# Layer-1 and final RMS normalisation: square, mean, root and scale steps spread over the tick schedule of ScalarE and VectorE, with the second token block's base tick moved

A Trainium2 kernel in raw Bass, reviewed for correctness before it was run.

## The reference

~~~python
import math
import jax, jax.numpy as jnp
from jax import lax
import numpy as np
D_MODEL = 1024
BATCH = 1
SEQ = 256
DEPTH = 2
N_MIXERS = 2
N_GLA_LAYERS = (DEPTH + 1) // 2
N_DIFF_LAYERS = DEPTH // 2
RMS_EPS = 1e-6
GLA_HEADS = 4
GLA_DK = D_MODEL // 2 // GLA_HEADS
GLA_DV = D_MODEL // GLA_HEADS
GLA_GATE_RANK = 16
GLA_TAU = 16.0
GLA_CHUNK = 64
GLA_QK = GLA_HEADS * GLA_DK
GLA_V = GLA_HEADS * GLA_DV
GLA_IN = 2 * GLA_QK + 2 * GLA_V + GLA_GATE_RANK
DIFF_HEADS = D_MODEL // 128
DIFF_DH = 64
DIFF_DV = 2 * DIFF_DH
DIFF_QK = 2 * DIFF_HEADS * DIFF_DH
DIFF_VW = DIFF_HEADS * DIFF_DV
DIFF_IN = 2 * DIFF_QK + DIFF_VW
ROPE_DIMS = DIFF_DH // 4
ROPE_THETA = 500000.0
Q_BLOCK = 128
PEER_HEADS = 8
PEER_NKEYS = 128
PEER_N_EXPERTS = PEER_NKEYS * PEER_NKEYS
PEER_DKEY = 128
PEER_TOPK = 16
PEER_TOKEN_BLOCK = 128
kernel_name = "hybrid_gla_diffattn_peer"
def rmsnorm(x, g):
    xf = x.astype(jnp.float32)
    y = xf * lax.rsqrt(jnp.mean(xf * xf, axis=-1, keepdims=True) + RMS_EPS)
    return (y * g.astype(jnp.float32)).astype(x.dtype)
def gla_mixer(h, w_in, w_gate_up, b_gate, g_norm, w_out):
    B, S, _ = h.shape
    nC = S // GLA_CHUNK
    proj = h @ w_in
    q, k, v, r, glr = jnp.split(
        proj, [GLA_QK, 2 * GLA_QK, 2 * GLA_QK + GLA_V, 2 * GLA_QK + 2 * GLA_V], axis=-1)
    glog = jax.nn.log_sigmoid((glr @ w_gate_up + b_gate).astype(jnp.float32)) / GLA_TAU
    def heads(t, d):
        return t.reshape(B, nC, GLA_CHUNK, GLA_HEADS, d).transpose(0, 3, 1, 2, 4)
    q = heads(q, GLA_DK) * (GLA_DK ** -0.5)
    k = heads(k, GLA_DK)
    v = heads(v, GLA_DV)
    cum = jnp.cumsum(heads(glog, GLA_DK), axis=3)
    last = cum[:, :, :, -1:, :]
    mid = cum[:, :, :, GLA_CHUNK // 2 - 1:GLA_CHUNK // 2, :]
    a = jnp.einsum('bhncd,bhnjd->bhncj', q * jnp.exp(cum - mid), k * jnp.exp(mid - cum))
    causal = jnp.tril(jnp.ones((GLA_CHUNK, GLA_CHUNK), dtype=bool))
    a = jnp.where(causal, a, 0.0)
    o_intra = jnp.einsum('bhncj,bhnjv->bhncv', a, v)
    kv = jnp.einsum('bhncd,bhncv->nbhdv', k * jnp.exp(last - cum), v)
    chunk_decay = jnp.exp(last[:, :, :, 0, :]).transpose(2, 0, 1, 3)
    def step(state, inp):
        dec, kv_c = inp
        return dec[..., None] * state + kv_c, state
    init = jnp.zeros((B, GLA_HEADS, GLA_DK, GLA_DV), kv.dtype)
    _, states = lax.scan(step, init, (chunk_decay, kv))
    o_inter = jnp.einsum('bhncd,nbhdv->bhncv', q * jnp.exp(cum), states)
    o = (o_intra + o_inter).transpose(0, 2, 3, 1, 4).reshape(B, S, GLA_HEADS, GLA_DV)
    o = rmsnorm(o, g_norm).reshape(B, S, GLA_V) * jax.nn.silu(r.astype(jnp.float32))
    return o.astype(h.dtype) @ w_out
def rope_partial(t, cos, sin):
    half = ROPE_DIMS // 2
    x1, x2, rest = t[..., :half], t[..., half:ROPE_DIMS], t[..., ROPE_DIMS:]
    return jnp.concatenate([x1 * cos - x2 * sin, x2 * cos + x1 * sin, rest], axis=-1).astype(t.dtype)
def diff_mixer(h, positions, w_in, lq1, lk1, lq2, lk2, g_norm, w_out, lambda_init):
    B, S, _ = h.shape
    nQ = S // Q_BLOCK
    proj = h @ w_in
    q, k, v = jnp.split(proj, [DIFF_QK, 2 * DIFF_QK], axis=-1)
    q = q.reshape(B, S, 2 * DIFF_HEADS, DIFF_DH)
    k = k.reshape(B, S, 2 * DIFF_HEADS, DIFF_DH)
    v = v.reshape(B, S, DIFF_HEADS, DIFF_DV)
    inv_freq = ROPE_THETA ** (-jnp.arange(0, ROPE_DIMS, 2, dtype=jnp.float32) / ROPE_DIMS)
    ang = positions.astype(jnp.float32)[..., None] * inv_freq
    cos, sin = jnp.cos(ang)[:, :, None, :], jnp.sin(ang)[:, :, None, :]
    q = rope_partial(q, cos, sin) * (DIFF_DH ** -0.5)
    k = rope_partial(k, cos, sin)
    q = q.reshape(B, S, DIFF_HEADS, 2, DIFF_DH)
    k = k.reshape(B, S, DIFF_HEADS, 2, DIFF_DH)
    lam = (jnp.exp(jnp.sum(lq1.astype(jnp.float32) * lk1.astype(jnp.float32)))
           - jnp.exp(jnp.sum(lq2.astype(jnp.float32) * lk2.astype(jnp.float32)))
           + lambda_init)
    qb = q.reshape(B, nQ, Q_BLOCK, DIFF_HEADS, 2, DIFF_DH).transpose(1, 0, 2, 3, 4, 5)
    key_idx = jnp.arange(S)
    def block(args):
        q_blk, i = args
        s = jnp.einsum('bqhmd,bkhmd->bhmqk', q_blk, k).astype(jnp.float32)
        q_idx = i * Q_BLOCK + jnp.arange(Q_BLOCK)
        mask = key_idx[None, :] <= q_idx[:, None]
        p = jax.nn.softmax(jnp.where(mask, s, -jnp.inf), axis=-1)
        attn = p[:, :, 0] - lam * p[:, :, 1]
        return jnp.einsum('bhqk,bkhv->bqhv', attn.astype(v.dtype), v)
    o = lax.map(block, (qb, jnp.arange(nQ)))
    o = o.transpose(1, 0, 2, 3, 4).reshape(B, S, DIFF_HEADS, DIFF_DV)
    o = rmsnorm(o, g_norm) * (1.0 - lambda_init)
    return o.reshape(B, S, DIFF_VW) @ w_out
def peer(h, w_query, sub_keys, expert_u, expert_v):
    B, S, D = h.shape
    tokens = h.reshape(-1, PEER_TOKEN_BLOCK, D)
    def block(x_blk):
        T = x_blk.shape[0]
        qry = (x_blk @ w_query).reshape(T, PEER_HEADS, 2, PEER_DKEY)
        scores = jnp.einsum('thpd,hpnd->thpn', qry, sub_keys).astype(jnp.float32)
        top_s, top_i = lax.top_k(scores, PEER_TOPK)
        cand_s = top_s[:, :, 0, :, None] + top_s[:, :, 1, None, :]
        cand_i = top_i[:, :, 0, :, None] * PEER_NKEYS + top_i[:, :, 1, None, :]
        cand_s = cand_s.reshape(T, PEER_HEADS, PEER_TOPK * PEER_TOPK)
        cand_i = cand_i.reshape(T, PEER_HEADS, PEER_TOPK * PEER_TOPK)
        best_s, best_pos = lax.top_k(cand_s, PEER_TOPK)
        idx = jnp.take_along_axis(cand_i, best_pos, axis=-1)
        gate = jax.nn.softmax(best_s, axis=-1)
        u = expert_u[idx]
        act = jax.nn.gelu(jnp.einsum('thkd,td->thk', u, x_blk), approximate=False)
        vsel = expert_v[idx]
        return jnp.einsum('thk,thkd->td', (gate * act).astype(vsel.dtype), vsel)
    return lax.map(block, tokens).reshape(B, S, D)
def setup_inputs(seed: int = 0) -> dict:
    key = jax.random.key(seed)
    ks = jax.random.split(key, 24)
    f32 = jnp.float32
    D = D_MODEL
    def nrm(k, shape, scale):
        return jax.random.normal(k, shape, f32) * scale
    x = jax.random.normal(ks[0], (BATCH, SEQ, D), f32)
    positions = jnp.broadcast_to(jnp.arange(SEQ, dtype=jnp.int32)[None, :], (BATCH, SEQ))
    return {
        "x": x,
        "positions": positions,
        "norm_mix": 1.0 + nrm(ks[1], (DEPTH, D), 0.02),
        "norm_ffn": 1.0 + nrm(ks[2], (DEPTH, D), 0.02),
        "norm_final": 1.0 + nrm(ks[3], (D,), 0.02),
        "gla_w_in": nrm(ks[4], (N_GLA_LAYERS, D, GLA_IN), D ** -0.5),
        "gla_w_gate_up": nrm(ks[5], (N_GLA_LAYERS, GLA_GATE_RANK, GLA_QK), GLA_GATE_RANK ** -0.5),
        "gla_b_gate": nrm(ks[6], (N_GLA_LAYERS, GLA_QK), 0.1),
        "gla_norm": 1.0 + nrm(ks[7], (N_GLA_LAYERS, GLA_HEADS, GLA_DV), 0.02),
        "gla_w_out": nrm(ks[8], (N_GLA_LAYERS, GLA_V, D), GLA_V ** -0.5),
        "diff_w_in": nrm(ks[9], (N_DIFF_LAYERS, D, DIFF_IN), D ** -0.5),
        "diff_lambda_q1": nrm(ks[10], (N_DIFF_LAYERS, DIFF_DH), 0.1),
        "diff_lambda_k1": nrm(ks[11], (N_DIFF_LAYERS, DIFF_DH), 0.1),
        "diff_lambda_q2": nrm(ks[12], (N_DIFF_LAYERS, DIFF_DH), 0.1),
        "diff_lambda_k2": nrm(ks[13], (N_DIFF_LAYERS, DIFF_DH), 0.1),
        "diff_norm": 1.0 + nrm(ks[14], (N_DIFF_LAYERS, DIFF_HEADS, DIFF_DV), 0.02),
        "diff_w_out": nrm(ks[15], (N_DIFF_LAYERS, DIFF_VW, D), DIFF_VW ** -0.5),
        "peer_w_query": nrm(ks[16], (DEPTH, D, PEER_HEADS * 2 * PEER_DKEY), D ** -0.5),
        "peer_sub_keys": nrm(ks[17], (DEPTH, PEER_HEADS, 2, PEER_NKEYS, PEER_DKEY), PEER_DKEY ** -0.5),
        "peer_u": nrm(ks[18], (DEPTH, PEER_N_EXPERTS, D), D ** -0.5),
        "peer_v": nrm(ks[19], (DEPTH, PEER_N_EXPERTS, D), PEER_HEADS ** -0.5),
    }
def reference(x, positions, norm_mix, norm_ffn, norm_final,
              gla_w_in, gla_w_gate_up, gla_b_gate, gla_norm, gla_w_out,
              diff_w_in, diff_lambda_q1, diff_lambda_k1, diff_lambda_q2, diff_lambda_k2,
              diff_norm, diff_w_out,
              peer_w_query, peer_sub_keys, peer_u, peer_v):
    h = x
    for i in range(DEPTH):
        hn = rmsnorm(h, norm_mix[i])
        j = i // N_MIXERS
        if i % N_MIXERS == 0:
            mix = gla_mixer(hn, gla_w_in[j], gla_w_gate_up[j], gla_b_gate[j],
                            gla_norm[j], gla_w_out[j])
        else:
            lambda_init = 0.8 - 0.6 * math.exp(-0.3 * i)
            mix = diff_mixer(hn, positions, diff_w_in[j], diff_lambda_q1[j], diff_lambda_k1[j],
                             diff_lambda_q2[j], diff_lambda_k2[j], diff_norm[j], diff_w_out[j],
                             lambda_init)
        h = h + mix.astype(h.dtype)
        ff = peer(rmsnorm(h, norm_ffn[i]), peer_w_query[i], peer_sub_keys[i], peer_u[i], peer_v[i])
        h = h + ff.astype(h.dtype)
    return rmsnorm(h, norm_final)
_drawn_inputs = setup_inputs
def setup_inputs(seed=0):
    import zlib
    import numpy as np
    out = dict(_drawn_inputs(seed))
    spreads = {}
    factors = {'norm_final': 3.006, 'diff_lambda_q1': 6.422, 'diff_norm': 3.406}
    for name, (base, spread) in spreads.items():
        noise = np.random.default_rng([zlib.crc32(name.encode()), seed]).standard_normal(out[name].shape)
        drawn = base * np.exp(spread * noise) if base else spread * noise
        out[name] = __import__('jax').numpy.asarray(drawn.astype(out[name].dtype))
    for name, factor in factors.items():
        out[name] = (out[name] * factor).astype(out[name].dtype)
    return out
~~~

## The kernel before

This version passed the check below.

Parts that the change does not touch are left out, as marked.

~~~python
import math
from contextlib import ExitStack
import numpy as np
import concourse.bass as bass
from concourse import mybir
P = 128
D = 1024
KD = D // P
SEQ = 256
NT = SEQ // P
EPS = 1e-6
NEG = -3.0e38
BANK = 512
GH, GDK, GDV, GCH, GRANK, GTAU = 4, 128, 256, 64, 16, 16.0
NCH = SEQ // GCH
DH, DDH, DDV = 8, 64, 128
ROPE, THETA = 16, 500000.0
PH, NK, TOPK = 8, 128, 16
HP = 2 * PH
SLOTS = PH * TOPK
PICKS = NT * SLOTS
NEXP = NK * NK
DIAGS = 8
LIST = 2 * TOPK
LISTS = SLOTS // LIST
TILES = 2 * NT
ROWS = TILES * SLOTS
FILL_NS = 1000
START = (0, 128, 256, 384)
BASE = (134, 262)
FINAL = 434
LANDED = 4
APART = 2
AHEAD = 7
TICKS = ROWS + LANDED + 4
IN_T, IN_STEP, TURN = 5, 0.65, 1.5
HEAD = 3
IN_END = [IN_T + KD * IN_STEP * (b + 1) + (TURN if b > 3 else 0) for b in range(6)]
ATT_T = IN_END[5] + TURN
NORM_O = ATT_T + (DH + 1) * HEAD + 1
OUT_T = NORM_O + 3
OUT_END = [OUT_T + 1 + KD * IN_STEP * (b + 1) for b in range(2)]
FFN_T = OUT_END[1] + 1
Q_T, Q_STEP = FFN_T + 4.5, 0.3
Q_END = [Q_T + 4 * KD * Q_STEP * (b + 1) for b in range(4)]
SEARCH_T, PAIR_T = Q_END[0] + 3, 16
SEARCH = [0, 17, 34, 52, 66, 84, 100, 112] + [t + SEARCH_T + PAIR_T * b for t in BASE for b in range(LISTS)]
SEARCH[10], SEARCH[11] = BASE[1] + 2, BASE[1] + IN_END[1] + 2
GATE_LAG, SETTLE_FIRST = 4, 5
FIVE_T = 13
ADD_T, HN2_T = (8, 13), 15
QUERY_T, QUERY_TICKS = {1: 11, 2: 20, 3: 28, 4: 42, 5: 57, 6: 74, 7: 90}, 14
TURN2_T = 24
EARLY_T = 6
O_BANK = (6, 2)
UNITS = (("q", 0), ("q", 1), ("k", 0), ("k", 1), ("v", 0), ("v", 1), ("r", 0), ("r", 1), ("v", 2), ("out", 0),
         ("out", 1), ("query", 0), ("v", 3), ("scores", 0), ("r", 2), ("r", 3), ("out", 2), ("out", 3), ("query", 1), ("scores", 1), ("query", 2),
         ("query", 3), ("scores", 2), ("query", 4), ("scores", 3), ("query", 5), ("scores", 4),
         ("query", 6), ("scores", 5), ("query", 7), ("scores", 6), ("scores", 7))
def query_ticks(n):
    return 4 if n <= 2 else QUERY_TICKS
def needed_at(n):
    return START[n // LISTS] + n % LISTS * LIST
SUM_LAG = 2
SUM_T = [n + LANDED + SUM_LAG for n in range(ROWS)]
WBLK = KD * 512
A_Q, A_K, A_V, A_R, A_HX, A_KEYT = 24576, 25600, 26624, 28672, 28672, 30720
A_WQ = 8192
A_AT, A_ST, A_KN = (2560, 0), (3072, 512, 1536), 4096
A_QRY, A_SC = 2560, (3072, 3584, 0, 512)
A_HN, A_CAND, A_EQ = 26624, 28672, 29184
A_FIRST = (28928, 29440)
L_GG, L_TS, L_TI, L_TIF, L_BS, L_BP, L_PAF, L_IJ, L_SM, L_END = 0, 256, 320, 384, 448, 480, 512, 576, 640, 644
L_PA = L_TI
A_HALF = (0, 2048, 16384, 18432)
A_DV, A_KT, A_KEYT1, A_FINAL = 26624, 28672, 30720, 30720
HALVES = 24
KEPT = {4: 24576, 5: 22528, 6: "work3", 7: 8192, 8: 4096}
RING = [n for n in range(NT * HALVES) if n % HALVES not in KEPT]
# ... lines 80 to 86 left out
ROW = 2 * D
FIRST = ("spare", 8192, 10240, 6144, 24576, 4096)
EARLY = ("spare", 8192, "work0", "work1", 10240, 6144, 24576, 4096, "work2", "work3")
LATE = ("raw0", "raw1", 12288, 14336, 20480, 10240, 6144, "spare")
# ... lines 91 to 104 left out
HOME, TURNS, BEFORE = homes()
ADDED = [0, 1] + [n for n in range(22, 80, 6)]
SUMMED = [n for n in range(ROWS) if n not in ADDED]
# ... lines 108 to 111 left out
def trunk_kernel(nc, x, x_t, gains_t, positions, norm_ffn, norm_final,
# ... lines 113 to 117 left out
    ALU, ACT, AX = mybir.AluOpType, mybir.ActivationFunctionType, mybir.AxisListType
    ctx = ExitStack()
    with ctx:
        def sb(name, shape, dt=f32):
            return ctx.enter_context(nc.sbuf_tensor(name, shape, dt))
        sems = {}
        def S(name):
            if name not in sems:
                sems[name] = ctx.enter_context(nc.semaphore(name))
# ... lines 127 to 147 left out
        bank_all = ctx.enter_context(nc.psum_tensor("banks", [P, 8 * BANK], f32))
# ... lines 149 to 156 left out
        G_MIX, G_GLA, G_DIFF, G_BG, G_FFN, G_FINAL = 0, 16, 24, 32, 36, 52
        ST_SS, ST_V, ST_Y, ST_T, ST_DEC, ST_Y0 = 0, 8, 16, 24, 32, 64
        words = hnT[:].rearrange("p m k t -> p (m k t)")
        dots, weights, places = (words[:, k * PICKS:(k + 1) * PICKS] for k in range(3))
# ... lines 161 to 170 left out
        X_HX, X_T, X_Q, X_K, X_QT, X_S, X_P, X_KEPT = range(8)
        X_TMP, X_ATT, X_O, X_SQ, X_QRY, X_SC, X_CAND, X_EQ = X_HX, X_HX, X_Q, X_K, X_Q, X_QT, X_P, X_HX
# ... lines 173 to 318 left out
        def _(pe):
# ... lines 320 to 527 left out
            def diff(m, t):
                def scores(n):
                    hh = n % DH
                    if n % DH:
                        pe.wait_ge(S("s_evicted"), n)
                    for half in range(2):
# ... lines 534 to 548 left out
                def outputs(n):
                    hh = n % DH
                    pe.wait_ge(S("attnT_ready"), n + 1)
                    for kt in range(m + 1):
                        last = nc.tensor.matmul(bank_all[:, 4 * BANK + hh * P:4 * BANK + (hh + 1) * P],
                                                x1(X_ATT, 512 + n % 2 * 256 + kt * P, P),
                                                ar(A_DV + kt * D + hh * DDV, DDV),
                                                start=(kt == 0), stop=(kt == m))
                    last.then_inc(S("diff_o_done"), 1)
                first = m * DH
                for k in range(DH + 2):
                    at(t + HEAD * k)
                    if k < DH:
                        scores(first + k)
                    if k >= 2:
                        outputs(first + k - 2)
                    at(t + HEAD * k + 1)
                    if 1 <= k <= DH:
                        attn_transposes(first + k - 1)
            def layer1(m):
                t = BASE[m]
                at(t + 3)
                pe.wait_ge(S("mix_rows"), m + 1)
# ... lines 572 to 599 left out
                gain_rows(G_FFN + KD, 6, "gains_spread")
                at(t + FFN_T + 3)
                pe.wait_ge(S("ffn1_rows"), m + 1)
                turn(hrows[:, m, :], 6, "ffn1_turned")
# ... lines 604 to 699 left out
        def _(act):
            A = nc.scalar.activation
# ... lines 702 to 704 left out
            act.dma_start(pos_i[:], positions.rearrange("o (m p) -> p (o m)", p=P),
                          allow_slow_non_contiguous=True).then_inc(S("pos_loaded"), 16)
            def root(n, width):
                act.wait_ge(S("mean_ready"), n)
                A(stat[:, ST_T:ST_T + width], stat[:, ST_V:ST_V + width], ACT.Sqrt).then_inc(S("root_ready"), 1)
            def hx_rows():
                act.preload_act_table(ACT.Sqrt)
                act.wait_ge(S("x0_loaded"), 16)
                A(raw[:, 0, :], h[:, 0, :], ACT.Square, accum_out=stat[:, ST_SS:ST_SS + 1]
                  ).then_inc(S("squares_summed"), 1)
                root(1, NT)
                act.wait_ge(sl, 16 * 2)
            def gate_low_out():
# ... lines 718 to 771 left out
            def o_squares(m):
                act.wait_ge(S("gla_o_done"), m + 1)
                for hh in range(GH):
                    last = A(squared(m)[:, hh * GDV:(hh + 1) * GDV],
                             bank_all[:, 2 * BANK + hh * GDV:2 * BANK + (hh + 1) * GDV], ACT.Square,
                             accum_out=stat[:, ST_SS + hh:ST_SS + hh + 1])
                last.then_inc(S("o_squares"), 1)
            def o_root(m):
                act.preload_act_table(ACT.Sqrt)
                root(2 + 2 * m, GH)
            def o_turned(m, ks):
                for k in ks:
# ... lines 784 to 787 left out
            def squares2(m):
                act.wait_ge(S("out_out"), 2 * m + 2)
                A(squared(m), h[:, m, :], ACT.Square, accum_out=stat[:, ST_SS:ST_SS + 1]
                  ).then_inc(S("squares_summed"), 1)
                root(3 + 2 * m, 1)
            def h0_turned(half):
                act.wait_ge(S("h0_transposed"), half + 1)
# ... lines 795 to 812 left out
            ticks = acted = raised = 0
            def expert_weight(n):
                o, turn = n % PICKS, summed_to(n) - 1
                act.wait_ge(S("u_dotted"), n + 1)
                A(dots[:, o:o + 1], dots[:, o:o + 1], ACT.Gelu).then_inc(S("gelu_done"), 1)
                act.wait_ge(S("settled"), n // LIST + 1)
                act.wait_ge(S("gelu_done"), n + 1)
                A(weights[:, o:o + 1], dots[:, o:o + 1], ACT.Copy, scale=ls(L_GG + o, 1)).then_inc(S("weighted"), 1)
                if n in ADDED:
                    return
                if turn == 0:
                    act.wait_ge(S("gla_o_done"), NT)
                if turn >= DIAGS:
                    act.wait_ge(S("v_used"), turn - DIAGS + 1)
                act.wait_ge(S("weighted"), n + 1)
                A(diags[:, turn % DIAGS * P:(turn % DIAGS + 1) * P], ident[:], ACT.Copy, scale=weights[:, o:o + 1]
                  ).then_inc(S("diag_ready"), 1)
            def at(t):
                nonlocal ticks, acted, raised
                while ticks < int(t):
                    while raised < TILES * LISTS and needed_at(raised) <= ticks:
                        gate_exps(raised)
                        raised += 1
                    while acted < ROWS and acted + LANDED <= ticks:
                        expert_weight(acted)
                        acted += 1
                    ticks += 1
            def evicted(dst, src, done, scale=1.0):
                A(dst, src, ACT.Copy, scale=scale).then_inc(S(done), 1)
            def gained1(turned, m, b, gain, done):
                act.wait_ge(S(turned), m + 1)
                for k in range(KD):
                    last = A(x1(X_T, k * P, P), bank_all[:, b * BANK + k * P:b * BANK + (k + 1) * P], ACT.Copy,
                             scale=gains[:, gain + k:gain + k + 1])
                last.then_inc(S(done), 1)
            def squares1(n, m):
                A(x1(X_HX), h[:, m, :], ACT.Square, accum_out=stat[:, ST_SS:ST_SS + 1]
                  ).then_inc(S("squares_summed"), 1)
                root(n, 1)
            def exps(n, m):
                w = (m + 1) * P
                act.wait_ge(S("max_ready"), n + 1)
                if n >= 2:
                    act.wait_ge(S("attn_ready"), n - 1)
                for half in range(2):
                    last = A(x1(X_P, n % 2 * 512 + half * 256, w), x1(X_S, n % 2 * 512 + half * 256, w), ACT.Exp,
                             bias=stat[:, 52 + (n % 2) * 2 + half:53 + (n % 2) * 2 + half],
                             accum_out=stat[:, 56 + (n % 2) * 2 + half:57 + (n % 2) * 2 + half])
                last.then_inc(S("exp_ready"), 1)
            def diff(m, t):
                w, first = (m + 1) * P, m * DH
                for k in range(DH + 1):
                    at(t + HEAD * k + 2)
                    if k < DH:
                        exps(first + k, m)
                    if k > 0:
                        n = first + k - 1
                        act.wait_ge(S("attn_transposed"), n + 1)
                        if k > 2:
                            act.wait_ge(S("diff_o_done"), n - 1)
                        evicted(x1(X_ATT, 512 + n % 2 * 256, w), bank(2 * m + n % 2)[:, 0:w], "attnT_ready")
                at(t + HEAD * (DH + 1) + 1)
                act.wait_ge(S("diff_o_done"), first + DH)
                for hh in range(DH):
                    last = A(x1(X_SQ, hh * DDV, DDV), bank_all[:, 4 * BANK + hh * DDV:4 * BANK + (hh + 1) * DDV],
                             ACT.Square, accum_out=stat[:, ST_SS + hh:ST_SS + hh + 1])
                last.then_inc(S("o1_squares"), 1)
                root(7 + 3 * m, DH)
            def layer1(m):
                t = BASE[m]
                at(t + 2 * m)
                act.wait_ge(S("h_updated"), 2 * (m + 1))
                squares1(6 + 3 * m, m)
                at(t + 3)
                gained1("mix_turned", m, 4, G_MIX + KD, "mix_T")
                for b in range(6):
                    at(t + IN_END[b])
                    act.wait_ge(S("half_used"), 24 * m + 2 * (b + 1))
                    evicted(x1((X_Q, X_K)[b // 2], b % 2 * 512, 512) if b < 4 else ar(A_DV + m * D + b % 2 * 512, 512),
                            bank((6, 7, 4, 5, 4, 5)[b]), "in1_evicted", DDH ** -0.5 if b < 2 else 1.0)
                    if b == 4:
                        act.wait_ge(S("q_turned"), m + 1)
                        evicted(x1(X_QT), bank(6, 2), "q_T")
                act.wait_ge(S("k_turned"), m + 1)
                A(ar(A_KT, DH * SEQ).rearrange("p (h k) -> p h k", k=SEQ)[:, :, m * P:(m + 1) * P],
                  bank(6, 2).rearrange("p (h k) -> p h k", k=P), ACT.Copy).then_inc(S("k_T"), 1)
                diff(m, t + ATT_T)
                at(t + OUT_T)
                gained1("o1_turned", m, 6, G_DIFF, "o1_T")
                at(t + FFN_T)
                act.wait_ge(S("out1_added"), 2 * (m + 1))
                squares1(8 + 3 * m, m)
                at(t + FFN_T + 3)
                act.wait_ge(S("ffn1_turned"), m + 1)
                evicted(x1(X_T), bank(6, 2), "ffn1_T")
                for b in range(4):
                    at(t + Q_END[b])
                    act.wait_ge(S("half_used"), 24 * m + 16 + 2 * (b + 1))
                    evicted(x1(X_QRY, b * 512, 512), bank(4 + b), "qry1_evicted")
                    at(t + Q_END[b] + (2 if b < 3 else 1))
                    act.wait_ge(S("scores1_done"), 4 * m + b + 1)
                    evicted(x1(X_SC, b * 512, 512), bank(4 + b), "sc1_evicted")
            def rows_copied():
                act.wait_ge(S("ffn1_rows"), NT)
                act.wait_ge(S("sc1_evicted"), 4 * NT)
                A(bank(6, 2), hrows[:, NT - 1, :], ACT.Copy).then_inc(S("rows_copied"), 1)
            hx_rows()
            gate_low_out()
            sincos()
            gla_abs()
            gla_exp()
            gla_ln()
            q_out(0)
            q_out(1)
            gla_exps()
            lam_exps()
            k_out(0)
            k_out(1)
            v_out(0)
            gla_keys()
            v_out(1)
            act.preload_act_table(ACT.Silu)
            o_squares(0)
            r_out(0)
            o_root(0)
            act.preload_act_table(ACT.Silu)
            r_out(1)
# ... lines 940 to 945 left out
            first_scores_out(0)
            first_query_out(1)
            first_scores_out(1)
            v_out(2)
            v_out(3)
            act.preload_act_table(ACT.Silu)
            r_out(2)
            at(EARLY_T)
            o_squares(1)
            o_root(1)
            act.preload_act_table(ACT.Silu)
            r_out(3)
            o_turned(1, range(KD // 2))
            at(ADD_T[1] + 1)
            squares2(1)
            at(QUERY_T[1] + query_ticks(1))
            query_out(1)
            scores_out(1)
            at(QUERY_T[2] + query_ticks(2))
            query_out(2)
            at(TURN2_T + 1)
            hn2_turned(0)
            hn2_turned(1)
            for n in range(3, 4 * NT):
                at(QUERY_T[n] + 4)
                scores_out(n - 1)
                at(QUERY_T[n] + query_ticks(n))
                query_out(n)
            at(QUERY_T[7] + QUERY_TICKS + 2)
            scores_out(4 * NT - 1)
            for m in range(NT):
                layer1(m)
            rows_copied()
            at(FINAL)
            act.wait_ge(S("h_updated"), 6)
            squares1(12, 0)
            act.preload_act_table(ACT.Gelu)
            at(TICKS)
            act.preload_act_table(ACT.Sqrt)
            act.wait_ge(S("h_updated"), 7)
            A(x1(X_HX, 0, 512), h[:, 1, 0:512], ACT.Square, accum_out=stat[:, ST_SS:ST_SS + 1]
              ).then_inc(S("squares_summed"), 1)
            act.wait_ge(S("h_updated"), 8)
            A(x1(X_HX, 512, 512), h[:, 1, 512:1024], ACT.Square, accum_out=stat[:, ST_SS + 1:ST_SS + 2]
              ).then_inc(S("squares_summed"), 1)
            root(13, 1)
            act.wait_ge(S("last_gained"), 1)
            act.wait_ge(S("scale_ready"), 13)
            A(ar(A_FINAL + D + 512, 512), x1(X_K, 0, 512), ACT.Copy, scale=stat[:, ST_Y:ST_Y + 1]
              ).then_inc(S("last_scaled"), 1)
            act.wait_ge(S("last_scaled"), 1)
            act.dma_start(out[0, P:2 * P, 512:1024], ar(A_FINAL + D + 512, 512)).then_inc(S("last_stored"), 16)
        @block.vector
        def _(dve):
            V = nc.vector
            chain = 0
            def link(ins):
                nonlocal chain
                chain += 1
                ins.then_inc(S("dve_chain"), 1)
                dve.wait_ge(S("dve_chain"), chain)
            def rsqrt(ss, v, y, t, n, width, roots):
                V.tensor_scalar(stat[:, v:v + n], stat[:, ss:ss + n], 1.0 / width, EPS, ALU.mult, ALU.add
                                ).then_inc(S("mean_ready"), 1)
                dve.wait_ge(S("mean_ready"), roots)
                dve.wait_ge(S("root_ready"), roots)
                link(V.reciprocal(stat[:, y:y + n], stat[:, t:t + n]))
                link(V.scalar_tensor_tensor(out=stat[:, t:t + n], in0=stat[:, y:y + n], scalar=-0.5,
                                            in1=stat[:, y:y + n], op0=ALU.mult, op1=ALU.mult))
                link(V.tensor_tensor(stat[:, t:t + n], stat[:, t:t + n], stat[:, v:v + n], ALU.mult))
                V.scalar_tensor_tensor(out=stat[:, y:y + n], in0=stat[:, t:t + n], scalar=1.5,
                                       in1=stat[:, y:y + n], op0=ALU.add, op1=ALU.mult).then_inc(S("scale_ready"), 1)
                dve.wait_ge(S("scale_ready"), roots)
            def hx_rows():
                link(V.memset(ar(A_HX + NT * P, P), 1.0))
                dve.wait_ge(S("x1_loaded"), 16)
                link(V.tensor_tensor_reduce(out=raw[:, 1, :], in0=h[:, 1, :], in1=h[:, 1, :], scale=1.0,
                                            scalar=0.0, op0=ALU.mult, op1=ALU.add,
                                            accum_out=stat[:, ST_SS + 1:ST_SS + 2]))
                dve.wait_ge(S("squares_summed"), 1)
                rsqrt(ST_SS, ST_V, ST_Y, ST_T, NT, D, 1)
                dve.wait_ge(S("ident_ready"), 1)
                for m in range(NT):
                    V.tensor_scalar(ar(A_HX + m * P, P), ident[:], stat[:, ST_Y + m:ST_Y + m + 1], None, ALU.mult
                                    ).then_inc(S("scale_diags"), 1)
            def hx_turned():
                dve.wait_ge(S("small_loaded"), 16 * 2)
                dve.wait_ge(S("xt_loaded"), 16)
                dve.wait_ge(S("scale_spread"), 1)
                spread = bank(7)[:, 0:SEQ].rearrange("p (m t) -> p m t", m=NT)
                for k in range(KD):
                    V.scalar_tensor_tensor(out=hnT[:, :, k, :], in0=hnT[:, :, k, :], scalar=gains[:, G_MIX + k:G_MIX + k + 1],
                                           in1=spread, op0=ALU.mult, op1=ALU.mult).then_inc(S("hnT_ready"), 1)
            def chunked(ap):
                return ap.rearrange("p (g c) -> p g c", c=GCH)
            def gla_z():
                dve.wait_ge(S("gate_done"), 1)
                for hh in range(GH):
                    last = V.tensor_scalar(g_z[:, hh * SEQ:(hh + 1) * SEQ], bank_all[:, hh * SEQ:(hh + 1) * SEQ],
                                           gains[:, G_BG + hh:G_BG + hh + 1], None, ALU.add)
                last.then_inc(S("z_ready"), 1)
            def gla_ones():
                link(V.memset(g_ones, 1.0))
                link(V.memset(chunked(g_ones)[:, :, 0], 0.0))
            def gla_scan():
                dve.wait_ge(S("z_ready"), 1)
                dve.wait_ge(S("ln_ready"), 1)
                link(V.scalar_tensor_tensor(out=g_z, in0=g_z, scalar=0.0, in1=g_t, op0=ALU.min, op1=ALU.subtract))
                link(V.tensor_tensor_scan(g_cum, g_ones, g_z, 0.0, ALU.mult, ALU.add))
# ... lines 1055 to 1091 left out
            def o_rows(m):
                dve.wait_ge(S("o_squares"), m + 1)
                rsqrt(ST_SS, ST_V, ST_Y, ST_T, GH, GDV, 2 + 2 * m)
                for hh in range(GH):
                    o = ar(A_R + m * D + hh * GDV, GDV)
                    if hh % 2 == 0:
                        dve.wait_ge(S("r_out"), 2 * m + hh // 2 + 1)
                    last = V.scalar_tensor_tensor(
                        out=o, in0=bank_all[:, 2 * BANK + hh * GDV:2 * BANK + (hh + 1) * GDV],
                        scalar=stat[:, ST_Y + hh:ST_Y + hh + 1], in1=o, op0=ALU.mult, op1=ALU.mult)
                    if hh % 2:
                        last.then_inc(S("o_ready"), 1)
# ... lines 1104 to 1114 left out
            def hn2_rows(m):
                y = ST_Y if m else ST_Y0
                dve.wait_ge(S("squares_summed"), 2 + m)
                rsqrt(ST_SS, ST_V, y, ST_T, 1, D, 3 + 2 * m)
                dve.wait_ge(S("gffn_loaded"), 16)
                for half in range(2):
# ... lines 1121 to 1179 left out
            def diff(m, t):
                w, first = (m + 1) * P, m * DH
                def mask_and_max(n):
                    bf = n % 2
                    s2 = x1(X_S, bf * 512, 512).rearrange("p (a k) -> p a k", a=2)
                    p2 = bank(6, 2).rearrange("p (a k) -> p a k", a=2)
                    dve.wait_ge(S("s_done"), n + 1)
                    if n >= 2:
                        dve.wait_ge(S("exp_ready"), n - 1)
                    if m:
                        V.tensor_copy(s2[:, :, 0:P], p2[:, :, 0:P])
                    mask = causal_add[:].rearrange("p (a k) -> p a k", a=1).broadcast_to([P, 2, P])
                    V.tensor_tensor(s2[:, :, m * P:w], p2[:, :, m * P:w], mask, ALU.add
                                    ).then_inc(S("s_evicted"), 1)
                    dve.wait_ge(S("s_evicted"), n + 1)
                    V.tensor_reduce(stat[:, 52 + 2 * bf:54 + 2 * bf], s2[:, :, 0:w], AX.X, ALU.max, negate=True
                                    ).then_inc(S("max_ready"), 1)
                def combined(n):
                    bf = n % 2
                    dve.wait_ge(S("exp_ready"), n + 1)
                    if n > first:
                        dve.wait_ge(S("attn_ready"), n)
                    link(V.reciprocal(stat[:, 62:64], stat[:, 56 + 2 * bf:58 + 2 * bf]))
                    link(V.tensor_tensor(stat[:, 63:64], stat[:, 63:64], stat[:, 61:62], ALU.mult))
                    second = x1(X_P, bf * 512 + 256, w)
                    link(V.tensor_scalar(second, second, stat[:, 63:64], None, ALU.mult))
                    if n >= 2:
                        dve.wait_ge(S("attn_transposed"), n - 1)
                    V.scalar_tensor_tensor(out=x1(X_ATT, bf * 256, w), in0=x1(X_P, bf * 512, w), scalar=stat[:, 62:63],
                                           in1=second, op0=ALU.mult, op1=ALU.add
                                           ).then_inc(S("attn_ready"), 1)
                for k in range(DH + 1):
                    at(t + HEAD * k)
                    if k > 0:
                        combined(first + k - 1)
                    at(t + HEAD * k + 1)
                    if k < DH:
                        mask_and_max(first + k)
                at(t + HEAD * (DH + 1) + 2)
                dve.wait_ge(S("o1_squares"), m + 1)
                rsqrt(ST_SS, ST_V, ST_Y, ST_T, DH, DDV, 7 + 3 * m)
                for hh in range(DH):
                    last = V.tensor_scalar(x1(X_O, hh * DDV, DDV),
                                           bank_all[:, 4 * BANK + hh * DDV:4 * BANK + (hh + 1) * DDV],
                                           stat[:, ST_Y + hh:ST_Y + hh + 1], 1.0 - lam_init, ALU.mult, ALU.mult)
                last.then_inc(S("o1_rows"), 1)
            def mix_rows(m):
                t = BASE[m]
                at(t + 2 * m)
                add_experts(m)
                at(t + 1)
                dve.wait_ge(S("squares_summed"), 4 + 2 * m)
                rsqrt(ST_SS, ST_V, ST_Y, ST_T, 1, D, 6 + 3 * m)
                V.tensor_scalar(x1(X_HX), h[:, m, :], stat[:, ST_Y:ST_Y + 1], None, ALU.mult
                                ).then_inc(S("mix_rows"), 1)
            def turned(m, s):
                at(BASE[m] + IN_END[2 * s + 1] + 1)
                dve.wait_ge(S("in1_evicted"), 6 * m + 2 * s + 2)
                rope((X_Q, X_K)[s], m)
            def attended(m):
                t = BASE[m]
                diff(m, t + ATT_T)
                for b in range(2):
                    at(t + OUT_END[b])
                    dve.wait_ge(S("half_used"), 24 * m + 14 + 2 * b)
                    hs = h[:, m, b * 512:(b + 1) * 512]
                    V.tensor_tensor(hs, hs, bank(4 + b), ALU.add).then_inc(S("out1_added"), 1)
                at(t + FFN_T + 1)
                dve.wait_ge(S("squares_summed"), 5 + 2 * m)
                rsqrt(ST_SS, ST_V, ST_Y, ST_T, 1, D, 8 + 3 * m)
                dve.wait_ge(S("gains_spread"), m + 1)
                V.scalar_tensor_tensor(out=hrows[:, m, :], in0=h[:, m, :], scalar=stat[:, ST_Y:ST_Y + 1],
                                       in1=bank(6, 2), op0=ALU.mult, op1=ALU.mult
                                       ).then_inc(S("ffn1_rows"), 1)
            steps = 0
            def step(ins):
                nonlocal steps
                steps += 1
                ins.then_inc(S("search_step"), 1)
            def ordered():
                dve.wait_ge(S("search_step"), steps)
            def dot(n):
                if n < ROWS - APART:
                    wait_landed(dve, n)
                else:
                    dve.wait_ge(S(f"u_loaded{n}"), 16)
                o = n % PICKS
                normed = hrows[:, o // SLOTS, :]
                if n >= ROWS - SLOTS:
                    dve.wait_ge(S("rows_copied"), 1)
                    normed = bank(6, 2)
                V.tensor_tensor_reduce(out=u_row(n), in0=u_row(n), in1=normed, scale=1.0,
                                       scalar=0.0, op0=ALU.mult, op1=ALU.add, accum_out=dots[:, o:o + 1]
                                       ).then_inc(S("u_dotted"), 1)
            def added(n):
                if added_to(n) > 1:
                    dve.wait_ge(S("v_added"), added_to(n) - 1)
                dve.wait_ge(S("weighted"), n + 1)
                o = n % PICKS
                V.scalar_tensor_tensor(out=h[:, 0, :], in0=v_row(n), scalar=weights[:, o:o + 1], in1=h[:, 0, :],
                                       op0=ALU.mult, op1=ALU.add).then_inc(S("v_added"), 1)
            ticks = settled = 0
            def at(t):
                nonlocal ticks, settled
                while ticks < int(t):
# ... lines 1285 to 1416 left out
                e3 = e.rearrange("p (s k) -> p s k", k=TOPK)
                e4 = e.rearrange("p (q s k) -> p q s k", q=2, s=TOPK)
                ordered()
                step(V.tensor_tensor(e3, ls(L_PAF, 2 * TOPK).unsqueeze(2).broadcast_to([P, 2 * TOPK, TOPK]),
                                     iota[:].unsqueeze(1).broadcast_to([P, 2 * TOPK, TOPK]), ALU.is_equal))
                ordered()
                step(V.tensor_tensor(e4, e4, ls(tif, 2 * TOPK).rearrange("p (q k) -> p q k", q=2).unsqueeze(2)
                                     .broadcast_to([P, 2, TOPK, TOPK]), ALU.mult))
                ordered()
                step(V.tensor_reduce(ls(L_IJ, 2 * TOPK), e3, AX.X, ALU.add))
                ordered()
                step(V.tensor_scalar(ls(L_IJ, TOPK), ls(L_IJ, TOPK), float(NK), 0.0, ALU.mult, ALU.add))
                ordered()
                V.tensor_tensor(places[:, c:c + TOPK].bitcast(i32), ls(L_IJ, TOPK), ls(L_IJ + TOPK, TOPK),
                                ALU.add).then_inc(S(("first_listed", "listed")[j]), 1)
            def settle(n):
                g3 = ls(L_GG + n * LIST % PICKS, LIST).rearrange("p (g k) -> p g k", k=TOPK)
                sm = L_SM
                dve.wait_ge(S("gate_exps"), n + 1)
                step(V.tensor_reduce(ls(sm, 2), g3, AX.X, ALU.add))
                ordered()
                step(V.reciprocal(ls(sm + 2, 2), ls(sm, 2)))
                ordered()
                V.tensor_tensor(g3, g3, ls(sm + 2, 2).unsqueeze(2).broadcast_to([P, 2, TOPK]), ALU.mult
                                ).then_inc(S("settled"), 1)
            def add_experts(tile):
                m = tile % NT
                dve.wait_ge(S("v_used"), summed_to((tile + 1) * SLOTS - 1))
                if tile == 0 and ADDED:
                    dve.wait_ge(S("v_added"), len(ADDED))
                for half in range(2):
                    hs = h[:, m, half * 512:(half + 1) * 512]
                    V.tensor_tensor(hs, hs, bank(2 * m + half), ALU.add).then_inc(S("h_updated"), 1)
            def final(m):
                add_experts(NT + m)
                dve.wait_ge(S("squares_summed"), 8 + m)
                rsqrt(ST_SS, ST_V, ST_Y, ST_T, 1, D, 12 + m)
                dve.wait_ge(S("gains_spread"), NT + 1)
                V.scalar_tensor_tensor(out=ar(A_FINAL + m * D, D), in0=h[:, m, :], scalar=stat[:, ST_Y:ST_Y + 1],
                                       in1=bank(4, 2), op0=ALU.mult, op1=ALU.mult).then_inc(S("out_ready"), 1)
            def final_rows():
                dve.wait_ge(S("half_summed"), 1)
                V.tensor_tensor(h[:, 1, 0:512], h[:, 1, 0:512], bank(2), ALU.add).then_inc(S("h_updated"), 1)
                dve.wait_ge(S("v_used"), summed_to(ROWS - 1))
                V.tensor_tensor(h[:, 1, 512:1024], h[:, 1, 512:1024], bank(3), ALU.add).then_inc(S("h_updated"), 1)
                dve.wait_ge(S("h_updated"), 8)
                dve.wait_ge(S("gains_spread"), NT + 1)
                V.tensor_tensor(x1(X_K, 0, 512), h[:, 1, 512:1024], bank(5), ALU.mult
                                ).then_inc(S("last_gained"), 1)
                dve.wait_ge(S("squares_summed"), 10)
                link(V.tensor_tensor(stat[:, ST_SS:ST_SS + 1], stat[:, ST_SS:ST_SS + 1], stat[:, ST_SS + 1:ST_SS + 2], ALU.add))
                rsqrt(ST_SS, ST_V, ST_Y, ST_T, 1, D, 13)
                V.scalar_tensor_tensor(out=ar(A_FINAL + D, 512), in0=h[:, 1, 0:512],
                                       scalar=stat[:, ST_Y:ST_Y + 1], in1=bank(4),
                                       op0=ALU.mult, op1=ALU.mult).then_inc(S("out_ready"), 1)
            gla_ones()
            hx_rows()
            hx_turned()
            angles()
            reduced(0)
            reduced(1)
            gla_z()
            gla_scan()
            gla_arguments()
            lam_dots()
            gla_q_k()
            minus_lambda()
            gla_causal()
            gla_state(0)
            o_rows(0)
            o_turned(0)
            gla_state(1)
# ... lines 1489 to 1517 left out
            for b in range(LISTS):
                search(3, b)
            at(FINAL)
            final(0)
            at(TICKS)
            final_rows()
_INS = ["x", "x_t", "gains_t", "positions", "norm_ffn", "norm_final",
# ... lines 1525 to 1527 left out
_OUTS = [((1, SEQ, D), "float32")]
def kernel(**inputs):
# ... lines 1530 to 1549 left out
    for name in _INS:
        a = _np.ascontiguousarray(inputs[name])
        arrays[f"in_{name}_dram"] = a
        args.append(nc.dram_tensor(f"in_{name}_dram", a.shape, _mybir.dt.from_np(a.dtype), kind="ExternalInput").ap())
    for i, (shape, dtype) in enumerate(_OUTS):
        dt = _mybir.dt.from_np(_np.dtype(dtype))
        args.append(nc.dram_tensor(f"out_{i}_dram", shape, dt, kind="ExternalOutput").ap())
# ... lines 1557 to 1560 left out
~~~

## The change

ScalarE and VectorE hand the RMS statistics to each other several times per norm, and each hand-off made one engine idle. The change splits `rsqrt` into `mean_of` and `scale_of`, takes `root` out of `squares1`, and puts `at(...)` calls between the halves so that expert dots and weights fill the waits. `BASE[1]` moves from 262 to 264, and the `2 * m` offset for the second block is dropped, so its expert sum is still added at tick 264 and the later steps keep one common spacing.

~~~diff
--- before.py
+++ after.py
@@ -26,9 +26,9 @@
 TILES = 2 * NT
 ROWS = TILES * SLOTS
 FILL_NS = 1000
 START = (0, 128, 256, 384)
-BASE = (134, 262)
+BASE = (134, 264)
 FINAL = 434
 LANDED = 4
 APART = 2
 AHEAD = 7
@@ -844,12 +844,11 @@
                 for k in range(KD):
                     last = A(x1(X_T, k * P, P), bank_all[:, b * BANK + k * P:b * BANK + (k + 1) * P], ACT.Copy,
                              scale=gains[:, gain + k:gain + k + 1])
                 last.then_inc(S(done), 1)
-            def squares1(n, m):
+            def squares1(m):
                 A(x1(X_HX), h[:, m, :], ACT.Square, accum_out=stat[:, ST_SS:ST_SS + 1]
                   ).then_inc(S("squares_summed"), 1)
-                root(n, 1)
             def exps(n, m):
                 w = (m + 1) * P
                 act.wait_ge(S("max_ready"), n + 1)
                 if n >= 2:
@@ -876,14 +875,17 @@
                 for hh in range(DH):
                     last = A(x1(X_SQ, hh * DDV, DDV), bank_all[:, 4 * BANK + hh * DDV:4 * BANK + (hh + 1) * DDV],
                              ACT.Square, accum_out=stat[:, ST_SS + hh:ST_SS + hh + 1])
                 last.then_inc(S("o1_squares"), 1)
+                at(t + HEAD * (DH + 1) + 2)
                 root(7 + 3 * m, DH)
             def layer1(m):
                 t = BASE[m]
-                at(t + 2 * m)
+                at(t)
                 act.wait_ge(S("h_updated"), 2 * (m + 1))
-                squares1(6 + 3 * m, m)
+                squares1(m)
+                at(t + 2)
+                root(6 + 3 * m, 1)
                 at(t + 3)
                 gained1("mix_turned", m, 4, G_MIX + KD, "mix_T")
                 for b in range(6):
                     at(t + IN_END[b])
@@ -900,9 +902,11 @@
                 at(t + OUT_T)
                 gained1("o1_turned", m, 6, G_DIFF, "o1_T")
                 at(t + FFN_T)
                 act.wait_ge(S("out1_added"), 2 * (m + 1))
-                squares1(8 + 3 * m, m)
+                squares1(m)
+                at(t + FFN_T + 1)
+                root(8 + 3 * m, 1)
                 at(t + FFN_T + 3)
                 act.wait_ge(S("ffn1_turned"), m + 1)
                 evicted(x1(X_T), bank(6, 2), "ffn1_T")
                 for b in range(4):
@@ -977,9 +981,11 @@
                 layer1(m)
             rows_copied()
             at(FINAL)
             act.wait_ge(S("h_updated"), 6)
-            squares1(12, 0)
+            squares1(0)
+            at(FINAL + 2)
+            root(12, 1)
             act.preload_act_table(ACT.Gelu)
             at(TICKS)
             act.preload_act_table(ACT.Sqrt)
             act.wait_ge(S("h_updated"), 7)
@@ -1003,20 +1009,24 @@
                 nonlocal chain
                 chain += 1
                 ins.then_inc(S("dve_chain"), 1)
                 dve.wait_ge(S("dve_chain"), chain)
-            def rsqrt(ss, v, y, t, n, width, roots):
+            def mean_of(ss, v, n, width, roots):
                 V.tensor_scalar(stat[:, v:v + n], stat[:, ss:ss + n], 1.0 / width, EPS, ALU.mult, ALU.add
                                 ).then_inc(S("mean_ready"), 1)
                 dve.wait_ge(S("mean_ready"), roots)
+            def scale_of(v, y, t, n, roots):
                 dve.wait_ge(S("root_ready"), roots)
                 link(V.reciprocal(stat[:, y:y + n], stat[:, t:t + n]))
                 link(V.scalar_tensor_tensor(out=stat[:, t:t + n], in0=stat[:, y:y + n], scalar=-0.5,
                                             in1=stat[:, y:y + n], op0=ALU.mult, op1=ALU.mult))
                 link(V.tensor_tensor(stat[:, t:t + n], stat[:, t:t + n], stat[:, v:v + n], ALU.mult))
                 V.scalar_tensor_tensor(out=stat[:, y:y + n], in0=stat[:, t:t + n], scalar=1.5,
                                        in1=stat[:, y:y + n], op0=ALU.add, op1=ALU.mult).then_inc(S("scale_ready"), 1)
                 dve.wait_ge(S("scale_ready"), roots)
+            def rsqrt(ss, v, y, t, n, width, roots):
+                mean_of(ss, v, n, width, roots)
+                scale_of(v, y, t, n, roots)
             def hx_rows():
                 link(V.memset(ar(A_HX + NT * P, P), 1.0))
                 dve.wait_ge(S("x1_loaded"), 16)
                 link(V.tensor_tensor_reduce(out=raw[:, 1, :], in0=h[:, 1, :], in1=h[:, 1, :], scale=1.0,
@@ -1216,21 +1226,25 @@
                     if k < DH:
                         mask_and_max(first + k)
                 at(t + HEAD * (DH + 1) + 2)
                 dve.wait_ge(S("o1_squares"), m + 1)
-                rsqrt(ST_SS, ST_V, ST_Y, ST_T, DH, DDV, 7 + 3 * m)
+                mean_of(ST_SS, ST_V, DH, DDV, 7 + 3 * m)
+                at(t + HEAD * (DH + 1) + 3)
+                scale_of(ST_V, ST_Y, ST_T, DH, 7 + 3 * m)
                 for hh in range(DH):
                     last = V.tensor_scalar(x1(X_O, hh * DDV, DDV),
                                            bank_all[:, 4 * BANK + hh * DDV:4 * BANK + (hh + 1) * DDV],
                                            stat[:, ST_Y + hh:ST_Y + hh + 1], 1.0 - lam_init, ALU.mult, ALU.mult)
                 last.then_inc(S("o1_rows"), 1)
             def mix_rows(m):
                 t = BASE[m]
-                at(t + 2 * m)
+                at(t)
                 add_experts(m)
-                at(t + 1)
+                at(t + 2)
                 dve.wait_ge(S("squares_summed"), 4 + 2 * m)
-                rsqrt(ST_SS, ST_V, ST_Y, ST_T, 1, D, 6 + 3 * m)
+                mean_of(ST_SS, ST_V, 1, D, 6 + 3 * m)
+                at(t + 3)
+                scale_of(ST_V, ST_Y, ST_T, 1, 6 + 3 * m)
                 V.tensor_scalar(x1(X_HX), h[:, m, :], stat[:, ST_Y:ST_Y + 1], None, ALU.mult
                                 ).then_inc(S("mix_rows"), 1)
             def turned(m, s):
                 at(BASE[m] + IN_END[2 * s + 1] + 1)
@@ -1245,9 +1259,11 @@
                     hs = h[:, m, b * 512:(b + 1) * 512]
                     V.tensor_tensor(hs, hs, bank(4 + b), ALU.add).then_inc(S("out1_added"), 1)
                 at(t + FFN_T + 1)
                 dve.wait_ge(S("squares_summed"), 5 + 2 * m)
-                rsqrt(ST_SS, ST_V, ST_Y, ST_T, 1, D, 8 + 3 * m)
+                mean_of(ST_SS, ST_V, 1, D, 8 + 3 * m)
+                at(t + FFN_T + 2)
+                scale_of(ST_V, ST_Y, ST_T, 1, 8 + 3 * m)
                 dve.wait_ge(S("gains_spread"), m + 1)
                 V.scalar_tensor_tensor(out=hrows[:, m, :], in0=h[:, m, :], scalar=stat[:, ST_Y:ST_Y + 1],
                                        in1=bank(6, 2), op0=ALU.mult, op1=ALU.mult
                                        ).then_inc(S("ffn1_rows"), 1)
@@ -1448,10 +1464,13 @@
                     hs = h[:, m, half * 512:(half + 1) * 512]
                     V.tensor_tensor(hs, hs, bank(2 * m + half), ALU.add).then_inc(S("h_updated"), 1)
             def final(m):
                 add_experts(NT + m)
+                at(FINAL + 2)
                 dve.wait_ge(S("squares_summed"), 8 + m)
-                rsqrt(ST_SS, ST_V, ST_Y, ST_T, 1, D, 12 + m)
+                mean_of(ST_SS, ST_V, 1, D, 12 + m)
+                at(FINAL + 3)
+                scale_of(ST_V, ST_Y, ST_T, 1, 12 + m)
                 dve.wait_ge(S("gains_spread"), NT + 1)
                 V.scalar_tensor_tensor(out=ar(A_FINAL + m * D, D), in0=h[:, m, :], scalar=stat[:, ST_Y:ST_Y + 1],
                                        in1=bank(4, 2), op0=ALU.mult, op1=ALU.mult).then_inc(S("out_ready"), 1)
             def final_rows():
~~~

## The check

The check is the build for the chip, then a run in the instruction-level simulator with its race detector on. The run must end, and the outputs must be finite and agree with the reference within bounds. The ways it can end:

A. it passes
B. a data race: two accesses to the same memory (SBUF, PSUM or DRAM) that nothing orders, a PSUM bank conflict among them
C. a semaphore race: a wait that different increments can meet, or an increment or clear that is not ordered with a wait and can change what the wait sees
D. deadlock or hang: instructions wait on each other for ever, whether the build finds the cycle, the simulator stops, or the run times out
E. NaN or inf turns up in an output or on the way
F. wrong values: finite, but they differ from the reference by more than the check allows
G. a read of memory that was never written or still holds another tile's data, or an access out of bounds
H. the build refuses the kernel: no space, an operand or instruction that the hardware rules do not allow, or a check of the builder such as low-precision accumulation
I. the chip stops the program with an error

## The review, before the run

**Counts.** `mean_ready`, `root_ready` and `scale_ready` are still raised once per norm in the old order: 6, 7, 8 for m=0, 9, 10, 11 for m=1, then 12 and 13. `squares_summed` is met at 4, 5, 6, 7, 8 and 10 as before. Each has one producing engine, so no wait can be met by a different increment.

**Statistics columns.** `ST_SS`, `ST_V` and `ST_T` now live across an `at(...)`. The background work shown there (`dot`, `added`, `settle`, `expert_weight`) touches `dots`, `weights`, `diags`, `h` and the lists, not `stat`. ScalarE cannot overwrite `ST_SS` before `mean_of` has read it, because `root` waits on `mean_ready` first. Safe.

**`X_HX`.** `squares1` uses it as a junk output. VectorE writes it in `mix_rows` only after `squares_summed`. Safe. The arithmetic is the same as before.

**Hand-offs at the new ticks.** In the mix step ScalarE reaches `root` at t+2, VectorE reaches `scale_of` at t+3, and TensorE waits for `mix_rows` at t+3. The FFN step has the same form: root at +1, scale at +2, TensorE at +3. No engine has to run background work that depends on the hand-off itself. The diag ring of 8 leaves about six ticks between ScalarE's weight for a row and TensorE's use of the diag it replaces.

**The base shift.** Every pause that `layer1(1)` already had from `at(t + 3)` on is now two ticks later in absolute terms. Row ticks are absolute and did not move. The sensitive place is the end of ScalarE's `layer1(1)`, followed by `rows_copied()`.

- The last pause is `at(t + Q_END[b] + (2 if b < 3 else 1))` with b=3.
- `IN_END[5]` = 37.7, `ATT_T` = 39.2, `OUT_T` = 70.2, `FFN_T` = 82.6, `Q_T` = 87.1 and `Q_END[3]` = 125.5.
- Before: 262 + 126.5 = 388.5, so `at(388)`. The loop body runs with `ticks` up to 387. `acted + LANDED <= ticks` admits rows up to 383.
- After: 264 + 126.5 = 390.5, so `at(390)`. The body runs up to 389 and admits rows 384 and 385.

`expert_weight(384)` begins with `act.wait_ge(S("u_dotted"), n + 1)`, which is 385. Only `dot` is seen to raise `u_dotted`, one per row in order, so the wait needs `dot(384)`.

In `dot`, `n >= ROWS - SLOTS` is 384 >= 512 - 128, which is true. VectorE therefore first does `dve.wait_ge(S("rows_copied"), 1)`.

The increment of `rows_copied` is in ScalarE's own `rows_copied()`, called after `layer1(1)` returns. In ScalarE's stream it therefore comes after `expert_weight(384)`.

The cycle closes. ScalarE waits for dot 384, VectorE holds dot 384 until `rows_copied`, and ScalarE's copy is queued behind the wait. No timing can break it, since both engines execute in program order. The old base cleared this by exactly one tick. TensorE and the row gathers then stall behind the missing diag and slots.

**Other effects of the shift.** Searches 12 to 15 start at 363.7, 379.7, 395.7 and 411.7, against needs at 384, 416, 448 and 480. That is tighter by two ticks. With `PAIR_T` = 16 the first should finish near 380, before row 384. Searches 10 and 11 move to 266 and 281.4, needed at 320 and 352. `FINAL` = 434 still follows all of these.

**Not visible.** `homes()` and parts of `search` are left out, so slot reuse is judged only from the margins. The build looks unaffected, because no operand shape changes.

Least trust: the last `at` of ScalarE's `layer1(1)` against the `rows_copied` wait in `dot`.

A 3%, B 2%, C 1%, D 91%, E 0.5%, F 1%, G 1%, H 0.5%, I 0%.

Forecast: D

## The result

The version deadlocked.

~~~text
DeadlockException: Deadlock detected!
simulate(): machine quiescent with 49 timeline(s) still parked — deadlock:
  core 0 I-12627: parked on SemWait { wait: SyncWait { sync_type: semaphore, id: 250, ant_name: Some("rows_copied"), wait_mode: sem_ge_imm, wait_value: Some(1), wait_reg: None }, receive_overhead_ns: 7 }
  core 0 I-12629: parked on DeviceAcquire { device: Engine { engine: DVE, component: WAIT_STAGE }, role: OTHER, parts: DeviceParts { mask: 65535, mode: 0 } }
  core 0 I-12631: parked on DeviceAcquire { device: Engine { engine: DVE, component: WAIT_STAGE }, role: OTHER, parts: DeviceParts { mask: 65535, mode: 0 } }
  core 0 I-12633: parked on DeviceAcquire { device: Engine { engine: DVE, component: WAIT_STAGE }, role: OTHER, parts: DeviceParts { mask: 65535, mode: 0 } }
  core 0 I-12635: parked on DeviceAcquire { device: Engine { engine: DVE, component: WAIT_STAGE }, role: OTHER, parts: DeviceParts { mask: 65535, mode: 0 } }
  core 0 I-12636: parked on DeviceAcquire { device: Engine { engine: DVE, component: WAIT_STAGE }, role: OTHER, parts: DeviceParts { mask: 65535, mode: 0 } }
  core 0 I-12637: parked on DeviceAcquire { device: Engine { engine: DVE, component: WAIT_STAGE }, role: OTHER, parts: DeviceParts { mask: 65535, mode: 0 } }
  core 0 I-12639: parked on DeviceAcquire { device: Engine { engine: DVE, component: WAIT_STAGE }, role: OTHER, parts: DeviceParts { mask: 65535, mode: 0 } }
  core 0 I-13699: parked on DeviceAcquire { device: Engine { engine: DVE, component: WAIT_STAGE }, role: OTHER, parts: DeviceParts { mask: 65535, mode: 0 } }
  core 0 I-158: parked on SemWait { wait: SyncWait { sync_type: semaphore, id: 126, ant_name: Some("out_ready"), wait_mode: sem_ge_imm, wait_value: Some(1), wait_reg: None }, receive_overhead_ns: 0 }
  core 0 I-1764: parked on SemWait { wait: SyncWait { sync_type: semaphore, id: 123, ant_name: Some("v_used"), wait_mode: sem_ge_imm, wait_value: Some(373), wait_reg: None }, receive_overhead_ns: 8 }
  core 0 I-5155: parked on DeviceAcquire { device: Engine { engine: PE, component: WAIT_STAGE }, role: OTHER, parts: DeviceParts { mask: 65535, mode: 0 } }
  core 0 I-5155: parked on SemWait { wait: SyncWait { sync_type: semaphore, id: 218, ant_name: Some("qry1_evicted"), wait_mode: sem_ge_imm, wait_value: Some(8), wait_reg: None }, receive_overhead_ns: 29 }
  core 0 I-5156: parked on DeviceAcquire { device: Engine { engine: PE, component: WAIT_STAGE }, role: OTHER, parts: DeviceParts { mask: 65535, mode: 0 } }
[cut]
~~~

## The repair

A later version passed the same check. Against the failing version:

~~~diff
--- before.py
+++ after.py
@@ -27,18 +27,19 @@
 ROWS = TILES * SLOTS
 FILL_NS = 1000
 START = (0, 128, 256, 384)
 BASE = (134, 264)
 FINAL = 434
 LANDED = 4
 APART = 2
 AHEAD = 7
 TICKS = ROWS + LANDED + 4
+COPIED = ROWS - SLOTS + 8
 IN_T, IN_STEP, TURN = 5, 0.65, 1.5
 HEAD = 3
 IN_END = [IN_T + KD * IN_STEP * (b + 1) + (TURN if b > 3 else 0) for b in range(6)]
 ATT_T = IN_END[5] + TURN
 NORM_O = ATT_T + (DH + 1) * HEAD + 1
 OUT_T = NORM_O + 3
 OUT_END = [OUT_T + 1 + KD * IN_STEP * (b + 1) for b in range(2)]
 FFN_T = OUT_END[1] + 1
 Q_T, Q_STEP = FFN_T + 4.5, 0.3
@@ -1275,19 +1276,19 @@
             def ordered():
                 dve.wait_ge(S("search_step"), steps)
             def dot(n):
                 if n < ROWS - APART:
                     wait_landed(dve, n)
                 else:
                     dve.wait_ge(S(f"u_loaded{n}"), 16)
                 o = n % PICKS
                 normed = hrows[:, o // SLOTS, :]
-                if n >= ROWS - SLOTS:
+                if n >= COPIED:
                     dve.wait_ge(S("rows_copied"), 1)
                     normed = bank(6, 2)
                 V.tensor_tensor_reduce(out=u_row(n), in0=u_row(n), in1=normed, scale=1.0,
                                        scalar=0.0, op0=ALU.mult, op1=ALU.add, accum_out=dots[:, o:o + 1]
                                        ).then_inc(S("u_dotted"), 1)
             def added(n):
                 if added_to(n) > 1:
                     dve.wait_ge(S("v_added"), added_to(n) - 1)
                 dve.wait_ge(S("weighted"), n + 1)
~~~

## Which parts matter

Each of these was run through the same check:

- only the part of the repair at lines 36 to 36 (from `IN_T, IN_STEP, TURN = 5, 0.65, 1.5`) of the failing version: deadlocked, as before

## Why

The fault is a cycle between ScalarE and VectorE. The line that closes it is `BASE = (134, 264)`.

**The ScalarE stream.** In `layer1(1)`, `t` is 264. The constants give `FFN_T` = 82.6, `Q_T` = 87.1, `Q_END[2]` = 115.9 and `Q_END[3]` = 125.5. The last three pauses are as follows.

- b=2, before its score eviction: 264 + 117.9, so `at(381)`.
- b=3, before its query eviction: 264 + 125.5, so `at(389)`.
- b=3, before its score eviction: 264 + 126.5, so `at(390)`.

The loop in `at` runs `while ticks < int(t)` and admits a row when `acted + LANDED <= ticks`. In `at(389)` the last trip has `ticks` = 388, which admits row 384. So `expert_weight(384)` stands in ScalarE's stream before three things: the eighth `qry1_evicted`, the eighth `sc1_evicted`, and the call `rows_copied()`.

**The cycle, in code order.**

1. ScalarE reaches `act.wait_ge(S("u_dotted"), n + 1)` with n = 384 and needs 385 dots.
2. VectorE reaches `dot(384)`. Since 384 >= 512 - 128, it first executes `dve.wait_ge(S("rows_copied"), 1)`.
3. The only increment of `rows_copied` shown is on ScalarE, behind the wait of step 1.

With the old base of 262 the last two pauses were `at(387)` and `at(388)`. They admitted rows up to 382 and 383, so `rows_copied()` came first, and row 384 was the very next row to be admitted.

**The message fits.**

- One timeline is parked on `rows_copied` >= 1, and others are parked on the VectorE wait stage.
- The wait on `qry1_evicted` >= 8, with TensorE's wait stage occupied, shows that the eighth query eviction never came. Together with the row count above, that places ScalarE inside `at(389)`.
- The wait on `v_used` >= 373 fits too. `ADDED` has 12 rows, so rows 0 to 383 contain 372 summed rows, and row 384 is the 373rd.

The printed part of the message does not show ScalarE's own wait on `u_dotted`; that link comes from the code.

**The repair.** It sets `COPIED = ROWS - SLOTS + 8`, which is 392, and changes the test to `if n >= COPIED:`. Dots 384 to 391 then read `hrows[:, o // SLOTS, :]`, which is `hrows[:, 1, :]`, the very row that `rows_copied` copies into `bank(6, 2)`. The values are the same.

ScalarE's `layer1(1)` admits rows only up to 385 before `rows_copied()`. Their dots no longer need the copy. Rows from 392 on come after the copy in ScalarE's order. Any threshold of 386 or more would break this cycle by the same count (not run), so 392 leaves six rows of margin.

This is a cure: the circular dependence is gone, and the run passed with the race detector on.

The definition of `COPIED` run alone still deadlocked, as expected, because nothing reads it. The changed `if` is the effective line, and it needs the definition. The repair contains nothing unrelated.

The passing version keeps `BASE[1]` at 264 and keeps the split into `mean_of` and `scale_of`, so neither is wrong in itself. Putting 262 back on its own was not run; by the arithmetic it would remove this cycle, but it would also move the second block's expert sum and its later steps two ticks earlier.

## On a chip

The same wait cycle would hang a chip: the Trainium skill's overview says that the engines run separate instruction streams joined only by semaphores, and its page "Debugging Trainium Hangs" names an unsatisfiable set of waits as a cause of kernel-level hangs. No chip run is shown.

## The review in hindsight

The forecast and the cycle were right. The deciding step was to turn the tick into a row number, "The body runs up to 389 and admits rows 384 and 385", and to set that against the `rows_copied` wait in `dot`.

One detail was wrong. The review looked only at the last pause, `at(390)`, and treated row 384 as first admitted there. The pause before it, `at(t + Q_END[b])` with b=3, is `at(389)`; its last trip has `ticks` = 388 and already admits row 384. ScalarE therefore stops before the eighth query eviction, not after it.

For that reason "TensorE and the row gathers then stall behind the missing diag and slots" is off for TensorE. The message shows TensorE's wait stage held at `qry1_evicted` >= 8. Evaluating the loop bound for both b=3 pauses would have shown this. The letter does not change.

## What to carry to other kernels

When background work is woven into an engine's stream by a tick count, moving a base tick can change program order. Recompute which background items each pause admits, at every late pause and not only the last. For each such item, list the waits it makes on another engine, and check that the other engine is not waiting for an increment that stands later in the first engine's own stream. Here the old base admitted rows up to 383, just short of row 384, the first whose dot waits on `rows_copied`, and a shift of two ticks went past it.
